# A change to a kernel

A Trainium2 kernel in raw Bass. Each change is traced through the code before it is run; then its result is given, and at the end why.

## The inputs

From the reference program:

~~~python
D_MODEL = 1024
BATCH = 1
SEQ = 256
DEPTH = 2
CHUNK = 64
N_A_LAYERS = DEPTH // 2
N_B_LAYERS = DEPTH - N_A_LAYERS
A_HEADS = 8
A_HEAD_K = 128
A_HEAD_V = 128
A_QK_WIDTH = A_HEADS * A_HEAD_K
A_V_WIDTH = A_HEADS * A_HEAD_V
A_CONV = 4
A_CONV_WIDTH = 2 * A_QK_WIDTH + A_V_WIDTH
A_IN_WIDTH = 2 * A_QK_WIDTH + 2 * A_V_WIDTH + 2 * A_HEADS
B_HEADS = 16
B_HEAD_DIM = 64
B_WIDTH = B_HEADS * B_HEAD_DIM
LEFT_CHUNKS = 8
BAND = (LEFT_CHUNKS + 1) * CHUNK
REL_CLIP = 256
FFN_DIM = 2816
FFN_CONV = 3
EPS = 1e-6
NEG_INF = -1e30
DEPTH_2 = 1
CTX_LEN = 256
GRID_W = 64
RET_HEADS = 4
RET_DK = 128
RET_DV = 128
RET_CHUNK = 128
RET_W = RET_HEADS * RET_DV
RET_SCALE = RET_DK ** -0.5
ATT_HEADS = 8
ATT_KV_HEADS = 2
ATT_GROUP = ATT_HEADS // ATT_KV_HEADS
ATT_HD = 64
ATT_W = ATT_HEADS * ATT_HD
ATT_SCALE = ATT_HD ** -0.5
Q_BLOCK = 128
MIX_W = RET_W + ATT_W
D_FF = 4 * D_MODEL
ROPE_BASE = 10000.0
RQ_OFF = 0
RK_OFF = RQ_OFF + RET_HEADS * RET_DK
RG_OFF = RV_OFF + RET_W
def setup_inputs(seed=0):
    out = dict(first_inputs(seed))
    for name, value in second_inputs(seed + 1).items():
        if name != "x":
            out[name + "_2"] = value
    return out
def setup_inputs(seed=0):
    import zlib
    import numpy as np
    out = dict(_drawn_inputs(seed))
    spreads = {}
    factors = {'a_out_norm': 4.377,
     'kv_norm': 8.0,
     'b_norm': 8.0,
     'b_rel_bias': 4.945,
     'f_norm': 2.922,
     'f_conv_b': 5.925,
     'final_norm': 2.784,
     'norm1_g_2': 8.0,
     'norm2_g_2': 8.0,
     'ret_gn_g_2': 8.0,
     'q_norm_g_2': 8.0,
     'k_norm_g_2': 8.0,
     'final_norm_g_2': 2.738}
    for name, (base, spread) in spreads.items():
        noise = np.random.default_rng([zlib.crc32(name.encode()), seed]).standard_normal(out[name].shape)
        drawn = base * np.exp(spread * noise) if base else spread * noise
        out[name] = jnp.asarray(drawn.astype(out[name].dtype))
    for name, factor in factors.items():
        out[name] = (out[name] * factor).astype(out[name].dtype)
    return out
~~~

## The kernel

This version passes the check below. Parts that the changes do not touch are left out, as marked.

~~~python
from contextlib import ExitStack, contextmanager
import numpy as np
import concourse.bass as bass
from concourse import mybir
F32 = mybir.dt.float32
F32R = mybir.dt.float32r
ALU = mybir.AluOpType
ACT = mybir.ActivationFunctionType
AX = mybir.AxisListType.X
P = 128
SEQ = 256
TT = SEQ // P
D = 1024
KD = D // P
EPS = 1e-6
# ... lines 16 to 30 left out
BLOCKS = {}
# ... lines 32 to 35 left out
    BLOCKS[_name] = (_n, _count)
# ... lines 37 to 62 left out
N_COLS = _c
CONSTS = {}
_c = 0
for _name, _count in (("ident", P), ("ones", P), ("tri", P), ("low", P), ("upT", P), ("join", 4 * P),
# ... lines 67 to 69 left out
N_CONSTS = _c
# ... lines 71 to 75 left out
    _c += _count
N_TABLES = _c
STAGED = {}
_s = 0
# ... lines 80 to 86 stand in the diff
SHIFTED = {n: i for i, n in enumerate(("ctx", "n1", "n2"))}
READY = {}
_c = 0
for _name in SCALED:
    READY[_name] = _c
    _c += 4
NORMED = {n: i for i, n in enumerate(("a", "ctx", "n1", "n2"))}
TAPS = {"up0": 0, "up1": 44}
DOWN_TURN_BANKS = (4, 6, 5, 7)
RES = {"down0": 4, "down1": 8, "x2": 10, "ff2": 14, "fin": 16}
PRODS = {"down0": 0, "down1": 22}
ACTS = {"down0": 0, "down1": 22, "ff2": 44}
AUX = 4
TOK_HEAD = [(16, 0), (20, 0), (8, 0), (12, 0), (16, 1), (20, 1)]
# ... lines 101 to 107 left out
class Steps:
    def __init__(self, eng, sem):
        self.eng, self.sem, self.n, self.base = eng, sem, 0, 0
    def put(self, ins):
        ins.then_inc(self.sem, 1)
        self.n += 1
        return self.n
    def wait(self, n):
        self.eng.wait_ge(self.sem, self.base + n)
    def do(self, ins):
        self.wait(self.put(ins))
# ... lines 119 to 126 left out
def turns(eng, count, body, steps=None, each=0, between=None, before_last=None):
    head = count % 4 or 4
    for j in range(head):
        body(0, j)
    if between:
        between()
    n = (count - head) // 4
    tail = 4 if n == 1 or before_last else 0
    n -= tail // 4
    if n > 0:
        with eng.Fori(0, n) as i:
            if steps is None:
                for j in range(4):
                    body(i, head + j)
            else:
                with steps.loop(i, n, 4 * each):
                    for j in range(4):
                        body(i, head + j)
    for j in range(count - tail, count) if count > head else ():
        if before_last and j == count - 1:
            before_last()
        body(0, j)
def one(m):
    return bass.ds(m, 1)
def build(nc, a, out):
    with ExitStack() as ctx:
        def sb(name, shape, dt=F32, where=ctx):
            return where.enter_context(nc.sbuf_tensor(name, shape, dt))
        def sem(name):
            return ctx.enter_context(nc.semaphore(name))
# ... lines 157 to 162 left out
        cols = sb("cols", [P, N_COLS])
        cst = sb("cst", [P, N_CONSTS])
        rows_a = sb("rows_a", [P, 152])
        stage = sb("stage", [P, 2, 2, SEQ])
        cv = sb("cv", [P, 2, 2, SEQ])
        gate1 = sb("gate1", [P, D])
        gate2 = sb("gate2", [P, D])
# ... lines 170 to 173 left out
        ssq = sb("ssq", [P, TT])
        ssq_part = sb("ssq_part", [P, TT])
        msq = sb("msq", [P, TT])
        rstd = sb("rstd", [P, TT])
        sqp = sb("sqp", [P, TT, 4])
        rd = sb("rd", [P, TT, SEQ])
        rdiag, rcol = rd[:, 0], rd[:, 1]
# ... lines 181 to 190 left out
        xn, xv, qk_t, rv, sg, aqkv, cakv = place(
# ... lines 192 to 216 left out
        with ExitStack() as s:
            sb("pad_m", [P, 2 * TT * D], where=s)
            baw = sb("baw", [P, KD, 16], where=s)
            baH = sb("baH", [P, KD, 16], F32R, where=s)
            baL = sb("baL", [P, KD, 16], F32R, where=s)
# ... lines 222 to 239 left out
        with ExitStack() as s:
# ... lines 241 to 243 left out
            rows_f = sb("rows_f", [P, D], where=s)
        with ExitStack() as s:
            p_b = sb("p_b", [P, 2, 4, 384], where=s)
            pT_b = sb("pT_b", [P, 2, 4, 384], where=s)
            kT = sb("kT", [P, KD, SEQ], where=s)
            qT = sb("qT", [P, KD, SEQ], where=s)
            vt = sb("vt", [P, TT, D], where=s)
            x2H = sb("x2H", [P, KD, SEQ], F32R, where=s)
            x2L = sb("x2L", [P, KD, SEQ], F32R, where=s)
# ... lines 253 to 259 stand in the diff
        early_in = sem("early_in")
        late_in = sem("late_in")
        final_in = sem("final_in")
        unit_in = [sem(f"unit_in{i}") for i in range(RAW)]
# ... lines 264 to 275 left out
        xn_done = sem("xn_done")
# ... lines 277 to 289 left out
        act_s = sem("act_s")
        dve_s = sem("dve_s")
        pool_s = sem("pool_s")
        c_ready = sem("c_ready")
        ba_done = sem("ba_done")
        ba_rows = sem("ba_rows")
        cond_ready = sem("cond_ready")
        cond_in = sem("cond_in")
# ... lines 298 to 304 left out
        g_dve = sem("g_dve")
        g_sum = sem("g_sum")
# ... lines 307 to 318 left out
        dg_pool = sem("dg_pool")
        diff_dve = sem("diff_dve")
        arg_pool = sem("arg_pool")
        row_pe = sem("row_pe")
# ... lines 323 to 392 left out
        K_ = {n: cst[:, o:o + c] for n, (o, c) in CONSTS.items()}
        ident = K_["ident"]
# ... lines 395 to 397 left out
        def _(sp):
            def unit(i, per, c, src, kk):
                if not (isinstance(i, int) and c < RAW):
                    sp.wait_ge(lo_done, i * per + (c - RAW + 1))
# ... lines 402 to 404 left out
                sp.dma_start(dst, src).then_inc(unit_in[c % RAW], 16)
            def feature_major(name, w, at):
                wk = w.rearrange("(k p) n -> p k n", p=P)
                def body(i, j):
                    for f in range(2):
                        unit(i, 8, U(name) + 2 * j + f, wk[:, :, bass.ds(at(i * 4 + j, f), P)], KD)
                turns(sp, BLOCKS[name][1], body)
            def token_major(name, w, c0, halves=(0, 1)):
                wk = w.rearrange("(k p) n -> p k n", p=P)
                def body(i, j):
# ... lines 415 to 417 left out
                turns(sp, BLOCKS[name][1], body)
            def win_units():
                wk = a["w_in_2"][0].rearrange("(k p) n -> p k n", p=P)
                c = U("win")
                for o, n in WIN:
                    kk = 1024 // n
                    for k in range(0, KD, kk):
                        unit(0, 8, c, wk[:, k:k + kk, o:o + n], kk)
                        c += 1
            def rows_of(name, w):
                wk = w.rearrange("(k p) n -> k p n", p=P)
                def body(i, j):
# ... lines 430 to 438 stand in the diff
            feature_major("up0", a["f_w_up"][0], lambda m, f: m * P + f * FF)
            rows_of("down0", a["f_w_down"][0])
            feature_major("k", a["w_kv"], lambda m, f: m * 256 + f * P)
            token_major("v", a["w_kv"], D)
            feature_major("q", a["b_w_q"][0], lambda m, f: m * 256 + f * P)
            token_major("wo_b", a["b_w_out"][0], 0)
            feature_major("up1", a["f_w_up"][1], lambda m, f: m * P + f * FF)
# ... lines 446 to 448 left out
            feature_major("ff1", a["w_ff1_2"][0], lambda m, f: m * 256 + f * P)
            rows_of("ff2", a["w_ff2_2"][0])
            for t in range(TT):
                sp.wait_ge(res_done, RES["fin"] - 1 + t)
                sp.dma_start(out[0, t * P:(t + 1) * P, :], h[:, t]).then_inc(out_done, 16)
            sp.wait_ge(out_done, 16 * TT)
        @block.tensor
        def _(pe):
            mm = nc.tensor.matmul
            def three(o, l, r, first, last, check=False):
                mm(o, l[0], r[0], start=first, stop=False, skip_group_check=check)
                mm(o, l[0], r[1], start=False, stop=False, skip_group_check=check)
                return mm(o, l[1], r[0], start=False, stop=last, skip_group_check=check)
            def bank(name, i, j):
                e = BANK[name] + j
                if not (isinstance(i, int) and e < 4):
# ... lines 465 to 468 left out
                return [w[:, c % SPLIT] for w in (wH, wL)]
            def row_scale(name):
                e = r_order.index(name)
# ... lines 472 to 479 stand in the diff
                    for f in range(2):
                        w = [y.rearrange("p (k n) -> p k n", k=KD) for y in w_unit(i, 8, U(name) + 2 * j + f)]
                        for k in range(KD):
                            if n and isinstance(i, int) and j == 0 and f == 0 and k % 2 == 0:
                                pe.wait_ge(x_ready, READY[n] + k // 2 + 1)
                            last = three(b[:, f * SEQ:(f + 1) * SEQ], [y[:, k] for y in w],
                                         [y[:, k] for y in x], k == 0, k == KD - 1)
# ... lines 487 to 493 stand in the diff
                        needs(g)
                    w = [y.rearrange("p (k n) -> p k n", k=4) for y in w_unit(i, 8, c + g)]
                    for t in range(TT):
                        for k in range(4):
                            last = three(b[:, t * 256:(t + 1) * 256],
# ... lines 499 to 502 left out
            def token_major(name, x, after=None, needs=None, halves=(0, 1)):
                def body(i, j):
                    token_block(bank(name, i, j), i, U(name) + 2 * j, x, needs if j == 0 else None, halves)
                    if after:
                        after(j)
                turns(pe, BLOCKS[name][1], body)
            def down(name, count):
                acc = [ps[AUX + 2 * t + c] for t in range(TT) for c in range(2)]
                def body(i, j):
# ... lines 512 to 541 left out
            def turn_rows(n, rows=xn):
                for t in range(TT):
                    pe.wait_ge(xn_done, 2 * NORMED[n] + t + 1)
# ... lines 545 to 549 left out
            def ready(n):
                pe.wait_ge(x_ready, READY[n] + 4)
            def gate_sums():
                pe.wait_ge(g_dve, 4)
# ... lines 554 to 556 left out
            def delta_front_pe():
                def query_sums():
                    pe.wait_ge(q_sq, 1)
                    pe.wait_ge(tok_act, 6)
                    for t in range(TT):
                        for n in range(8):
                            o = (8 * t + n) * 32
                            last = mm(ps[7][:, o:o + 32], tok[:, t, n], K_["ones"][:, 0:32], start=True, stop=True)
                    last.then_inc(q_ss, 1)
                def row(g):
                    pe.wait_ge(dg_pool, g + 1)
                    mm(ps[AUX + g][:], K_["ones"], dG[g].rearrange("p a b -> p (a b)"),
                       start=True, stop=True).then_inc(row_pe, 1)
                def to_tok(q):
                    if q < 4:
                        pe.wait_ge(mt_act, q + 1)
                    else:
                        pe.wait_ge(tok_act, q - 1)
                    f0, t = TOK_HEAD[q]
                    for f in range(4):
                        tr = nc.tensor.transpose(ps[TOK_BANK[q]][:, f * P:(f + 1) * P],
                                                 feat[:, f0 + f, t * P:(t + 1) * P], ident)
                    tr.then_inc(tok_pe, 1)
                def products(g, f0):
                    t, h0 = g // 2, 4 * (g % 2)
                    for x in range(4):
                        last = mm(ps[AUX + g][:, x * P:(x + 1) * P], feat[:, 8 + h0 + x, t * P:(t + 1) * P],
# ... lines 584 to 597 left out
                def turns_of(groups):
                    for g in groups:
                        pe.wait_ge(m_dve, g + 1)
                        turn(g, AUX + g).then_inc(mt_pe, 1)
# ... lines 602 to 719 left out
            def win_pe(X, C):
# ... lines 721 to 834 left out
                for u in (0, 1):
                    pe.wait_ge(x_ready, READY["n1"] + 2 * u + 2)
                    narrow(3, u, X).then_inc(unit_done, 1)
                for u in (2, 3):
                    wide((0, 3), u, X, 1 if u == 2 else None).then_inc(unit_done, 1)
                for u in (4, 5):
                    wide((1, 2), u, C)
                    wide((0, 3), u, X).then_inc(unit_done, 1)
                for u in range(6, 10):
                    wide((1, 2), u, X, 3 if u == 6 else None).then_inc(unit_done, 1)
                for u in range(10, 14):
                    wide((0, 3), u, C, 5 if u == 10 else None)
                    wide((1, 2), u, X, 7 if u == 10 else None).then_inc(unit_done, 1)
# ... lines 848 to 850 left out
                wide((0, 3), 14, X, 9).then_inc(unit_done, 1)
# ... lines 852 to 855 left out
                wide((0, 3), 15, X).then_inc(unit_done, 1)
# ... lines 857 to 859 left out
                wide((0, 3), 16, X).then_inc(unit_done, 1)
# ... lines 861 to 863 left out
                wide((0, 3), 17, X).then_inc(unit_done, 1)
                pe.wait_ge(m_tact, 1)
                narrow(1, 18, X).then_inc(unit_done, 1)
# ... lines 867 to 872 left out
                narrow(1, 19, X).then_inc(unit_done, 1)
# ... lines 874 to 881 left out
                narrow(1, 20, X).then_inc(unit_done, 1)
# ... lines 883 to 887 left out
                narrow(1, 21, X).then_inc(unit_done, 1)
# ... lines 889 to 899 left out
                att_turn(7)
                att_y(7)
                ret_turn(0)
# ... lines 903 to 921 stand in the diff
            feature_major("up0", Y, n="f0")
            down("down0", F_TILES)
            for b in range(4):
                pe.wait_ge(res_done, 2 * (b // 2) + 2)
                turn_pair(b, DOWN_TURN_BANKS[b])
            feature_major("k", X, n="kv")
            token_major("v", X)
            ready("q")
            feature_major("q", [x2H, x2L])
            band_pe()
            pe.wait_ge(y_ready, 8)
            token_major("wo_b", X, lambda j: turn_added("wo_b", j))
            feature_major("up1", Y, n="f1", between=lambda: turn_rows("ctx", ctx_in))
# ... lines 935 to 943 left out
        def _(act):
            st = Steps(act, act_s)
            fn = nc.scalar.activation
            def hi(i, per, c):
# ... lines 948 to 952 left out
                fn(wH[:, c % SPLIT], raw[:, c % RAW], ACT.Copy).then_inc(hi_done, 1)
# ... lines 954 to 956 left out
            def blocks(name, evacuate, after=None):
                def body(i, j):
                    act.wait_ge(unit_done, i * 8 + (U(name) + 2 * j + 2))
                    evacuate(i, j, ps[(BANK[name] + j) % 4]).then_inc(bank_free, 1)
                    ahead(i, U(name) + 2 * j)
                    if after:
                        after(i, j)
                turns(act, BLOCKS[name][1], body)
# ... lines 965 to 970 left out
            def added(name, n, gain, after=None):
                def part(j):
                    act.wait_ge(unstaged, STAGED[name] + j + 1)
                    for t in range(TT):
                        q = fn(xn[:, t, j * 256:(j + 1) * 256], h[:, t, j * 256:(j + 1) * 256], ACT.Square,
                               accum_out=sqp[:, t, j:j + 1])
                        if j == 3:
                            q.then_inc(sq_done, 1)
                for j in range(4):
# ... lines 980 to 986 left out
                    fn(stage[:, (STAGED[name] + j) % 2].rearrange("p a b -> p (a b)"), ps[(BANK[name] + j) % 4][:],
                       ACT.Copy).then_inc(bank_free, 1)
# ... lines 989 to 995 left out
            def projected(name, after=None):
# ... lines 997 to 1003 left out
                for t in range(TT):
                    fn(hf[:, t, 768:], h[:, t, 768:], ACT.Square, accum_out=ssq[:, t:t + 1]).then_inc(sq_done, 1)
            def staging(name, func=ACT.Copy, after=None, between=None, before=None, before_last=None):
                def body(i, j):
                    n = STAGED[name] + j
                    if before:
                        before(i, j)
                    act.wait_ge(unit_done, i * 8 + (U(name) + 2 * j + 2))
                    if not (isinstance(i, int) and n < 2):
                        act.wait_ge(unstaged, i * 4 + (n - 1))
                    b = ps[(BANK[name] + j) % 4]
                    fn(stage[:, n % 2].rearrange("p a b -> p (a b)"), b[:], func).then_inc(bank_free, 1)
                    ahead(i, U(name) + 2 * j)
                    if after:
                        after(i, j)
                turns(act, BLOCKS[name][1], body, between=between, before_last=before_last)
# ... lines 1020 to 1024 left out
            def first_tiles(name):
                def parts():
                    made(name, SPLIT - 1)
                    for m in range(SPLIT):
                        fn(aH[:, m], act_a[:, m], ACT.Copy).then_inc(a_hi, 1)
                return parts
            def down(name, count):
                def part(i, j):
                    m = j + SPLIT
                    act.wait_ge(unit_done, i * 4 + (U(name) + j + 1))
                    fn(aH[:, m % SPLIT], act_a[:, one(i * 4 + m)].rearrange("p a n -> p (a n)"),
                       ACT.Copy).then_inc(a_hi, 1)
                def body(i, j):
# ... lines 1038 to 1043 left out
            def squares(n, src, other=xn, after=None):
                for t in range(TT):
                    if after:
                        act.wait_ge(res_done, after(t))
                    fn(other[:, t], src[:, t], ACT.Square, accum_out=ssq[:, t:t + 1]).then_inc(sq_done, 1)
            def scaled(n, turn, gain, bias, oH, xv=xv, banks=(4, 5, 6, 7)):
# ... lines 1050 to 1059 left out
                for b in range(4):
# ... lines 1061 to 1068 left out
                    fn(oH[:, 2 * b:2 * b + 2], xv[:, 2 * b:2 * b + 2], ACT.Copy).then_inc(x_hi, 1)
# ... lines 1070 to 1073 left out
            def gates_act():
                act.wait_ge(g_dve, 1)
                ba = sm[:, 12:14, 0:16]
                fn(sm[:, 2, 0:16].rearrange("p (t n) -> p t n", t=TT), ba[:, :, 0:8], ACT.Exp, scale=-1.0)
                fn(sm[:, 14, 0:8], rows_a[:, 128:136], ACT.Exp)
                fn(sm[:, 15, 0:8], rows_a[:, 144:152], ACT.Exp).then_inc(g_act, 1)
                act.wait_ge(g_dve, 2)
                fn(sm[:, 4, 0:16], sm[:, 3, 0:16], ACT.Exp).then_inc(g_act, 1)
                act.wait_ge(g_dve, 3)
                fn(sm[:, 6], sm[:, 5], ACT.Ln).then_inc(g_act, 1)
            def query_squares():
                act.wait_ge(silu_done, 4)
                fn(q_sq_rows, feat[:, 0:8].rearrange("p h (t n) -> p h t n", t=TT), ACT.Square).then_inc(q_sq, 1)
            def delta_front_act():
                act.wait_ge(cond_in, 32)
                fn(gate1[:], gate1[:], ACT.Silu)
                fn(gate2[:], gate2[:], ACT.Silu).then_inc(cond_ready, 1)
                act.wait_ge(g_dve, 5)
# ... lines 1092 to 1107 left out
                def tok_rows(q):
                    f0, t = TOK_HEAD[q]
                    act.wait_ge(tok_pe, q + 1)
                    cp(tok[:, t, f0:f0 + 4].rearrange("p a b -> p (a b)"), ps[TOK_BANK[q]][:]).then_inc(tok_act, 1)
                def turned(g):
                    act.wait_ge(mt_pe, g + 1)
                    cp(MT[:, 4 * g:4 * g + 4].rearrange("p a b -> p (a b)"), ps[AUX + g][:]).then_inc(mt_act, 1)
# ... lines 1115 to 1156 left out
            def band_act():
                def exps(g):
                    b = g % 2
                    act.wait_ge(b_max, g + 1)
                    for x in range(4):
                        for t in range(TT):
                            c = slice(0, 256) if t else slice(256, 384)
                            e = fn(p_b[:, b, x, c], p_b[:, b, x, c], ACT.Exp, bias=st_b[:, b, 1, 2 * x + t:2 * x + t + 1],
                                   accum_out=st_b[:, b, 2, 2 * x + t:2 * x + t + 1])
# ... lines 1166 to 1181 left out
            def win_act():
# ... lines 1183 to 1203 left out
                def exps(i):
                    for t in range(TT):
                        c = 2 * (i % 2) + t
                        act.wait_ge(s_max, 2 * i + t + 1)
                        fn(ap_[:, i % 2, t], ps[ATT_PAIR[i % 2][t]][:], ACT.Exp, bias=st_p[:, 1, c:c + 1], scale=ATT_D ** -0.5,
                           accum_out=st_p[:, 2, c:c + 1]).then_inc(s_exp, 1)
# ... lines 1210 to 1275 left out
                act.wait_ge(res_done, RES["x2"])
# ... lines 1277 to 1331 left out
                ret_stats(0, "scale")
                probs_turned(7)
                ret_stats(1, "square")
                att_hi(7)
# ... lines 1336 to 1359 stand in the diff
            def ffn(l):
                up, down_ = f"up{l}", f"down{l}"
                if l == 1:
                    act.wait_ge(late_in, 64)
                    squares("ctx", ctx_in, xvc[:].rearrange("p (t k) n -> p t (k n)", t=TT))
# ... lines 1365 to 1369 left out
                def body(i, j):
# ... lines 1371 to 1375 left out
                    for f in range(2):
                        c = m + f * F_TILES
                        fn(cv[:, n % 2, f], stage[:, n % 2, f], ACT.Identity,
                           scale=cols[:, one(COLS[wname][0] + (F_TAPS - 1) * 2 * F_TILES + c)],
                           bias=cols[:, one(COLS[f"f_bias{l}"][0] + c)]).then_inc(tap_done, 1)
# ... lines 1381 to 1387 left out
            def part(c):
                for t in range(TT):
                    act.wait_ge(res_done, RES["down0"] - 4 + 2 * c + t + 1)
                    q = fn(xn[:, t, c * 512:(c + 1) * 512], h[:, t, c * 512:(c + 1) * 512], ACT.Square,
                           accum_out=sqp[:, t, c:c + 1])
# ... lines 1393 to 1402 left out
            act.wait_ge(rstd_done, STAT["kv"] + 1)
# ... lines 1404 to 1414 left out
            def two_norms(c):
                for src, mark, base, o, junk in ((h, res_done, RES["down1"] - 4, sqp, xn[:]),
                                                 (hf, hf_done, 0, sqf, xv[:].rearrange("p (t k) n -> p t (k n)", t=TT))):
                    for t in range(TT):
                        act.wait_ge(mark, base + 2 * c + t + 1)
                        q = fn(junk[:, t, c * 512:(c + 1) * 512], src[:, t, c * 512:(c + 1) * 512], ACT.Square, scale=D ** -0.5,
                               accum_out=o[:, t, c:c + 1])
# ... lines 1422 to 1427 left out
            scaled("n1", "n1", lambda k: gs1[:, k, 0:1], lambda k: modc[:, k, 0:1], xH)
            win_act()
            projected("wo_c")
            scaled("n2", "n2", lambda k: gs2[:, k:k + 1], lambda k: modc[:, 24 + k, 0:1], xH)
            staging("ff1", func=ACT.Relu, before_last=first_tiles("ff2"))
            down("ff2", FF2_TILES)
            squares("fin", h, after=lambda t: RES["ff2"] - 1 + t)
        @block.gpsimd
        def _(pool):
            def inverse_root(o, i):
                return nc.gpsimd.tensor_tensor(o, i, mhalf[:, 0:i.shape[1]], ALU.pow)
            nc.gpsimd.memset(mhalf[:], -0.5).then_inc(pool_s, 1)
            pool.wait_ge(pool_s, 1)
# ... lines 1441 to 1448 stand in the diff
                    fetched[0] += 1
                    if m >= MOD_RING:
                        pool.wait_ge(mod_used, mod_before(m - MOD_RING + 1))
                    pool.dma_start(mod_tile(m), a["w_mod_t"][m * P:(m + 1) * P, :]).then_inc(mod_in[m % MOD_RING], 16)
            fetched = [0]
            def gate_store(g):
                pool.wait_ge(gate_dve, g + 1)
                pool.dma_start(gate_hbm[g].rearrange("(p k) -> p k", p=P), gate_cols[:, g]).then_inc(gate_out, 16)
# ... lines 1457 to 1470 stand in the diff
                    ALU.mult).then_inc(dg_pool, 1)
            pool.wait_ge(silu_done, 8)
            mod_fetch(0)
            eye, band8, eye8 = (cst[:, CONSTS[n][0]:CONSTS[n][0] + CONSTS[n][1]] for n in ("ident", "band8", "eye8"))
# ... lines 1475 to 1479 left out
            for g in range(4):
                part = slice(4 * g, 4 * g + 4)
                pool.wait_ge(arg_dve, g + 1)
                ptt(AT[:, part], AT[:, part], four_of(cst[:, CONSTS["upT"][0]:CONSTS["upT"][0] + P]), ALU.add).then_inc(arg_pool, 1)
# ... lines 1484 to 1488 left out
            inverse_root(r32[:, 2, 16:32], r32[:, 2, 0:16]).then_inc(pw_out, 1)
# ... lines 1490 to 1499 left out
            for t in range(TT):
                z = zs[:, t].rearrange("p (a b) -> p a b", a=8)
                ptt(z, z, rows_a[:, 0:128].unsqueeze(1).broadcast_to([P, 8, 128]), ALU.mult).then_inc(scan_pool, 1)
                mod_fetch((12, 18)[t])
            for t in range(TT):
                pool.wait_ge(pw_in, 2 + t)
                inverse_root(r32[:, 1, 8 * t:8 * t + 8], r32[:, 0, 8 * t:8 * t + 8]).then_inc(pw_out, 1)
# ... lines 1507 to 1517 left out
            pool.dma_start(row_f1[:], a["rows_c"][:, 0:1024].partition_broadcast(P).rearrange("p a n -> p (a n)")).then_inc(late_in, 16)
            pool.dma_start(ctx_in[:], a["ctx_2"].rearrange("o (t p) d -> p (o t) d", p=P)).then_inc(late_in, 16)
            pool.dma_start(tb[:], a["tables"]).then_inc(late_in, 16)
            pool.dma_start(rows_c[:], a["rows_c"][:, 1024:1664].partition_broadcast(P).rearrange("p a n -> p (a n)")).then_inc(late_in, 16)
            norm("f1")
            norm("ctx")
            pool.wait_ge(x_ready, READY["ctx"] + 4)
            mod_fetch(56, 40)
            pool.wait_ge(ms_done, STAT["n1"] + 1)
            inverse_root(r4[:].rearrange("p a t -> p (a t)"), q4[:].rearrange("p a t -> p (a t)")).then_inc(rstd_done, 2)
# ... lines 1528 to 1532 left out
            for t in range(TT):
                pool.wait_ge(pw_in, 5 + t)
                inverse_root(st_a[:, t, 1, 0:8], st_a[:, t, 0, 0:8]).then_inc(pw_out, 1)
            gate_load(0, gate2)
            pool.wait_ge(pw_in, 7)
            inverse_root(st_r[:, 3, 0:4], st_r[:, 2, 0:4]).then_inc(pw_out, 1)
# ... lines 1539 to 1543 left out
            inverse_root(st_r[:, 3, 4:8], st_r[:, 2, 4:8]).then_inc(pw_out, 1)
# ... lines 1545 to 1550 left out
            pool.dma_start(rows_f[:], a["rows_c"][:, 1664:2688].partition_broadcast(P).rearrange("p a n -> p (a n)")).then_inc(final_in, 16)
            norm("fin")
        @block.vector
        def _(dve):
            st = Steps(dve, dve_s)
            tt = nc.vector.tensor_tensor
            ts = nc.vector.tensor_scalar
# ... lines 1558 to 1564 left out
            def rest(o, x, hi):
                return tt(o, x, hi.bitcast(F32), ALU.subtract)
            def lo(i, per, c):
# ... lines 1568 to 1570 left out
                rest(wL[:, c % SPLIT], raw[:, c % RAW], wH[:, c % SPLIT]).then_inc(lo_done, 1)
# ... lines 1572 to 1586 left out
            def blocks(name, before=None, each=0, before_last=None, after=None, between=None):
                def body(i, j):
                    if before:
                        before(i, j)
                    ahead(i, U(name) + 2 * j)
                    if after:
                        after(j)
                turns(dve, BLOCKS[name][1], body, st, each, before_last=before_last, between=between)
            def free(name, i, j):
                dve.wait_ge(bank_free, i * 4 + (BANK[name] + j + 1))
            def normed(n, src, o=None):
                dve.wait_ge(sq_done, 2 * STAT[n] + 2)
                if n == "n2":
                    st.do(tt(ssq[:], ssq[:], ssq_part[:], ALU.add))
                ts(msq[:], ssq[:], 1.0 / D, EPS, ALU.mult, ALU.add).then_inc(ms_done, 1)
                dve.wait_ge(rstd_done, STAT[n] + 1)
                for t in range(TT):
                    if o is None:
                        ts(xn[:, t], src[:, t], rstd[:, t:t + 1], None, ALU.mult).then_inc(xn_done, 1)
                    else:
                        o(t)
# ... lines 1608 to 1613 left out
            def scaled(n, turn, gain, bias, oH, oL, xv=xv, banks=(4, 5, 6, 7)):
# ... lines 1615 to 1625 left out
                for b in range(4):
                    dve.wait_ge(x_hi, 4 * e + b + 1)
                    rest(oL[:, 2 * b:2 * b + 2], xv[:, 2 * b:2 * b + 2], oH[:, 2 * b:2 * b + 2]).then_inc(x_ready, 1)
            def first_tiles(name):
                def parts():
                    for m in range(SPLIT):
                        dve.wait_ge(a_hi, ACTS[name] + m + 1)
                        rest(aL[:, m], act_a[:, m], aH[:, m]).then_inc(a_lo, 1)
                return parts
            def down(name, count, gate=None):
                def body(i, j):
# ... lines 1637 to 1672 left out
            def residual(name, gate=None, after=None):
                def body(i, j):
# ... lines 1675 to 1685 left out
            def added(name, n, gain, after=None):
                for j in range(4):
# ... lines 1688 to 1691 left out
                    tt(hc, hc, stage[:, (STAGED[name] + j) % 2], ALU.add).then_inc(unstaged, 1)
# ... lines 1693 to 1703 left out
            def mean_square(n, parts):
                dve.wait_ge(sq_done, 2 * STAT[n] + 2)
                st.do(nc.vector.tensor_reduce(ssq_part[:], sqp[:, :, 0:parts], AX, ALU.add))
                ts(msq[:], ssq_part[:], 1.0 / D, EPS, ALU.mult, ALU.add).then_inc(ms_done, 1)
            def scale_diagonal(n):
                dve.wait_ge(rstd_done, STAT[n] + 1)
                for t in range(TT):
                    ts(rdiag[:, t * P:(t + 1) * P], ident, rstd[:, t:t + 1], None, ALU.mult).then_inc(r_dve, 1)
# ... lines 1712 to 1716 left out
            def gates():
                ba = sm[:, 12:14, 0:16]
                v = lambda k: sm[:, k, 0:16].rearrange("p (t n) -> p t n", t=TT)
                nc.vector.tensor_copy(ba, ps[AUX + 1][:, 0:32].rearrange("p (t n) -> p t n", t=TT)).then_inc(g_dve, 1)
                dve.wait_ge(g_dve, 1)
                st.do(tt(v(1), ba[:, :, 8:16], rep(rows_a[:, 136:144], TT), ALU.add))
                st.do(ts(sm[:, 3, 0:16], sm[:, 1, 0:16], -1.0, None, ALU.mult))
                tt(sm[:, 3, 0:16], sm[:, 3, 0:16], sm[:, 1, 0:16], ALU.min).then_inc(g_dve, 1)
                dve.wait_ge(g_act, 1)
                st.do(ts(sm[:, 2, 0:16], sm[:, 2, 0:16], 1.0, None, ALU.add))
                st.do(nc.vector.reciprocal(sm[:, 0, 0:16], sm[:, 2, 0:16]))
                st.do(ts(sm[:, 4, 16:24], sm[:, 15, 0:8], -1.0, None, ALU.mult))
                dve.wait_ge(g_act, 2)
                ts(sm[:, 5], sm[:, 4], 1.0, None, ALU.add).then_inc(g_dve, 1)
                dve.wait_ge(g_dve, 3)
                st.do(ts(sm[:, 7], sm[:, 5], 1.0, None, ALU.is_equal))
                st.do(stt(sm[:, 9], sm[:, 5], -1.0, sm[:, 7], ALU.add, ALU.add))
                st.do(nc.vector.reciprocal(sm[:, 9], sm[:, 9]))
                dve.wait_ge(g_act, 3)
                st.do(tt(sm[:, 8], sm[:, 6], sm[:, 7], ALU.add))
                st.do(tt(sm[:, 8], sm[:, 8], sm[:, 4], ALU.mult))
                st.do(tt(sm[:, 8], sm[:, 8], sm[:, 9], ALU.mult))
                st.put(nc.vector.tensor_copy(lg[:], sm[:, 8, 16:24]))
                st.do(stt(sm[:, 1, 0:16], sm[:, 1, 0:16], 0.0, sm[:, 8, 0:16], ALU.max, ALU.add))
                stt(v(10), v(1), -1.0, rep(sm[:, 14, 0:8], TT), ALU.mult, ALU.mult).then_inc(g_dve, 1)
# ... lines 1742 to 1744 left out
            def gate_sums():
                dve.wait_ge(g_sum, 1)
                st.do(nc.vector.tensor_copy(sm[:, 16, 0:16], ps[7][:, 0:16]))
                tt(sm[:, 18, 0:8], ps[7][:, 16:24], sm[:, 16, 0:8], ALU.subtract).then_inc(g_dve, 1)
            def delta_front():
# ... lines 1750 to 1795 left out
                for g in range(4):
                    q4 = slice(4 * g, 4 * g + 4)
                    dve.wait_ge(row_pe, g + 1)
                    tt(AT[:, q4], four(ps[AUX + g][:]), bc(gc[:, q4], P), ALU.subtract).then_inc(diff_dve, 1)
# ... lines 1800 to 1820 left out
                for g in range(4):
                    q4 = slice(4 * g, 4 * g + 4)
                    dve.wait_ge(kq_pe, g + 1)
                    tt(AT[:, q4], four(ps[AUX + g][:]), AT[:, q4], ALU.mult).then_inc(at_dve, 1)
                ahead(0, U("z") + 6)
            def delta():
                dve.wait_ge(cond_ready, 1)
                for e, l in enumerate(LEVELS):
# ... lines 1829 to 1831 left out
                    for g in range(4):
                        q4 = slice(4 * g, 4 * g + 4)
                        dve.wait_ge(dbl_pe, 8 * e + g + 1)
                        if final:
                            tt(P_[:, q4], four(ps[AUX + g][:]), rep(join[:, e], 4), ALU.mult).then_inc(dbl_dve, 1)
# ... lines 1837 to 1893 left out
            def band():
                def maxima(g):
# ... lines 1896 to 1908 left out
                    ts(st_b[:, b, 1], st_b[:, b, 0], -1.0, None, ALU.mult).then_inc(b_max, 1)
# ... lines 1910 to 1930 left out
            def win_dve():
# ... lines 1932 to 1937 left out
                def key_squares():
                    dve.wait_ge(bank_free, bw + 2)
                    for t in range(TT):
# ... lines 1941 to 1945 left out
                        st.put(last) if t == 0 else last.then_inc(pw_in, 1)
                def query_squares(t):
# ... lines 1948 to 1951 left out
                    ts(st_a[:, t, 0, 0:8], st_a[:, t, 0, 0:8], 1.0 / ATT_D, EPS, ALU.mult, ALU.add).then_inc(pw_in, 1)
# ... lines 1953 to 1991 left out
                def rotate(first, t, count):
                    x = qk_t[:, t, first:first + 512].rearrange("p (n c) -> p n c", n=4)
                    x1, x2 = x[:, :, 0:64], x[:, :, 64:]
# ... lines 1995 to 2001 left out
                    tt(x2, x2, w, ALU.add).then_inc(m_rope, 1)
# ... lines 2003 to 2008 left out
                def maxima(i):
                    for t in range(TT):
# ... lines 2011 to 2013 left out
                        ts(st_p[:, 1, c:c + 1], st_p[:, 0, c:c + 1], -ATT_D ** -0.5, None, ALU.mult).then_inc(s_max, 1)
                def probabilities(i):
                    for t in range(TT):
# ... lines 2017 to 2020 left out
                        ts(w, w, st_p[:, 0, c:c + 1], None, ALU.mult).then_inc(s_prob, 1)
# ... lines 2022 to 2024 left out
                def att_lo(i):
                    r, k = 64 * (i // 2 % 2), 4 + i // 4 + 2 * (i % 2)
                    dve.wait_ge(y_hi, ATT_Y + i + 1)
                    rest(zL[r:r + 64, k], ps[ATT_PAIR[i % 2][0]][r:r + 64, 0:SEQ], zH[r:r + 64, k]).then_inc(y_ready, 1)
# ... lines 2029 to 2048 left out
                def ret_stats(part, step):
                    c = slice(4 * part, 4 * part + 4)
                    if step == "mean":
                        dve.wait_ge(gn_act[part], 1)
                        ts(st_r[:, 0, c], st_r[:, 0, c], -1.0 / HK, None, ALU.mult).then_inc(gn_dve[part], 1)
                    elif step == "variance":
                        dve.wait_ge(gn_act[part], 2)
                        ts(st_r[:, 2, c], st_r[:, 1, c], 1.0 / HK, EPS, ALU.mult, ALU.add).then_inc(pw_in, 1)
# ... lines 2057 to 2070 left out
                for t in range(TT):
                    ts(h[:, t], hf[:, t], r4[:, 0, t:t + 1], None, ALU.mult).then_inc(res_done, 1)
# ... lines 2073 to 2161 left out
                ret_lo(0)
                ret_lo(1)
            def by_tiles(gate):
                return gate[:].rearrange("p (n k) -> p k n", k=KD)
# ... lines 2166 to 2184 stand in the diff
                    st.put(tt(modc[:, 0:16, v], modc[:, 0:16, v], col("b_mod", 0, 16), ALU.add))
                st.wait(st.n)
                st.put(stt(gs1[:], modc[:, 8:16], 1.0, bc(col("norm1", 0, 8), 2), ALU.add, ALU.mult))
            def modulation_rest():
# ... lines 2189 to 2191 left out
                st.put(stt(gs2[:], modc[:, 32:40, 0], 1.0, col("norm2", 0, 8), ALU.add, ALU.mult))
            def last_gate():
                dve.wait_ge(mod_used, mod_before(MOD_TILES))
                tt(gate_cols[:, 1], modc[:, 40:48, 0], col("b_mod", 40, 8), ALU.add).then_inc(gate_dve, 1)
# ... lines 2196 to 2201 stand in the diff
                        dve.wait_ge(silu_done, i * 4 + (j - 1))
                    m = i * 4 + j
                    marks = [0, 0]
                    for d in range(taps):
                        for f in range(2):
                            o, x = cv[:, n % 2, f], stage[:, n % 2, f]
                            w = cols[:, one(COLS[wname][0] + (taps - 1 - d) * tiles + nextto(m, f))]
                            if d == 0:
                                marks[f] = st.put(ts(o, x, w, None, ALU.mult))
                                continue
                            st.wait(marks[f])
                            c = stt(o[:, d:], x[:, 0:SEQ - d], w, o[:, d:], ALU.mult, ALU.add)
                            if d == taps - 1 and f == 1:
                                c.then_inc(unstaged, 1)
                            else:
# ... lines 2217 to 2223 stand in the diff
            added("wo_a", "f0", lambda k: col("f_norm0", k), after=lambda j: mod_sums(1 if j < 3 else 0))
            def ffn(l):
                up, wname, si = f"up{l}", f"f_conv{l}", 12 + 22 * l
                row_scale(up)
# ... lines 2228 to 2232 left out
                def body(i, j):
# ... lines 2234 to 2256 left out
                    elif l == 1:
                        normed("ctx", ctx_in, lambda t: ts(ctx_in[:, t], ctx_in[:, t], rstd[:, t:t + 1], None,
                                                           ALU.mult).then_inc(xn_done, 1))
# ... lines 2260 to 2292 left out
            def final(row):
                def o(t):
                    stt(h[:, t], h[:, t], rstd[:, t:t + 1], row[:], ALU.mult, ALU.mult).then_inc(res_done, 1)
                return o
            dve.wait_ge(sq_done, 2 * STAT["n1"] + 2)
            st.put(stt(q4[:, 0], sqp[:, :, 0], EPS, sqp[:, :, 1], ALU.add, ALU.add))
            st.do(tt(q4[:, 1], sqf[:, :, 0], sqf[:, :, 1], ALU.add))
            stt(q4[:, 1], q4[:, 0], EPS, q4[:, 1], ALU.mult, ALU.add).then_inc(ms_done, 2)
            dve.wait_ge(rstd_done, STAT["n1"] + 1)
            for t in range(TT):
                ts(xn[:, t], hf[:, t], r4[:, 1, t:t + 1], None, ALU.mult).then_inc(xn_done, 1)
# ... lines 2304 to 2307 left out
            dve.wait_ge(res_done, RES["x2"])
# ... lines 2309 to 2376 left out
~~~

## The check

Each version is built for the chip and then run in the instruction-level simulator with its race detector on. The run must end, and the outputs must be finite and agree with the reference within bounds. A version can fail by a data race, a semaphore race, a deadlock, NaN or inf, wrong values, a read of memory that it has not written, or a refusal by the build. The simulator fills memory that was never written with NaN and refuses most reads of bytes that still belong to an earlier tile.

## Change 1, to the kernel above

~~~diff
--- before.py
+++ after.py
@@ -80,7 +80,7 @@
 for _name in ("qkv", "wo_a", "up0", "wo_b", "up1", "wo_c", "ff1"):
     STAGED[_name] = _s
     _s += BLOCKS[_name][1]
-STAT = {n: i for i, n in enumerate(("a", "f0", "kv", "f1", "ctx", "x2", "n1", "n2", "fin"))}
+STAT = {n: i for i, n in enumerate(("f0", "kv", "f1", "ctx", "x2", "n1", "n2", "fin"))}
 TURN = {n: i for i, n in enumerate(("a", "f0", "kv", "f1", "ctx", "n1", "n2"))}
 SCALED = {n: i for i, n in enumerate(("a", "f0", "kv", "q", "f1", "ctx", "n1", "n2"))}
 GAINED = {n: i for i, n in enumerate(("a", "f0", "kv", "q", "f1"))}
@@ -253,7 +253,12 @@
             slab = sb("slab", [P, B_HEADS, SEQ], where=s)
             st_b = sb("st_b", [P, 2, 3, 8], where=s)
         ps = [ctx.enter_context(nc.psum_tensor(f"ps{b}", [P, 512], F32)) for b in range(8)]
-        x_in = sem("x_in")
+        x_in = [sem(f"x_in{t}") for t in range(TT)]
+        ident_in = sem("ident_in")
+        cols_in = sem("cols_in")
+        first_sq = sem("first_sq")
+        first_ms = sem("first_ms")
+        first_root = sem("first_root")
         consts_in = sem("consts_in")
         slab_in = sem("slab_in")
         slab_masked = sem("slab_masked")
@@ -430,9 +435,8 @@
                     unit(i, 4, U(name) + j,
                          wk[one(i * 4 + j)].rearrange("a p n -> p (a n)"), 1)
                 turns(sp, 2 * BLOCKS[name][1], body)
-            sp.dma_start(h[:], a["x"].rearrange("o (t p) d -> p (o t) d", p=P)).then_inc(x_in, 16)
-            sp.dma_start(cst[:], a["consts"]).then_inc(consts_in, 16)
-            sp.dma_start(cols[:], a["cols"]).then_inc(consts_in, 16)
+            for t in range(TT):
+                sp.dma_start(h[:, t], a["x"][0, t * P:(t + 1) * P, :]).then_inc(x_in[t], 16)
             feature_major("qkv", a["a_w_in"][0], lambda m, f: m * 256 + f * P)
             token_major("z", a["a_w_in"][0], 3 * D)
             token_major("wo_a", a["a_w_out"][0], 0)
@@ -472,8 +476,10 @@
                 pe.wait_ge(bank_free, BANK[name])
                 pe.wait_ge(r_dve, 2 * e + 2)
                 mm(ps[(BANK[name] + 3) % 4][:, 0:SEQ], K_["ones"], rdiag[:], start=True, stop=True).then_inc(r_pe, 1)
-            def feature_major(name, x, between=None, n=None):
+            def feature_major(name, x, between=None, n=None, ahead_of=None, before_last=None):
                 def body(i, j):
+                    if ahead_of and isinstance(i, int):
+                        ahead_of(j)
                     if name in r_order and j == 3:
                         pe.wait_ge(r_done, r_order.index(name) + 1)
                     b = bank(name, i, j)
@@ -487,7 +493,7 @@
                         last.then_inc(unit_done, 1)
                     if name in r_order and isinstance(i, int) and j == 0:
                         row_scale(name)
-                turns(pe, BLOCKS[name][1], body, between=between)
+                turns(pe, BLOCKS[name][1], body, between=between, before_last=before_last)
             def token_block(b, i, c, x, needs=None, halves=(0, 1)):
                 for g, s in enumerate(halves):
                     if needs:
@@ -903,19 +909,21 @@
                 ret_turn(1)
             X, Y = [xH, xL], [yH, yL]
             X, Y = [xH, xL], [yH, yL]
-            pe.wait_ge(consts_in, 48)
+            pe.wait_ge(ident_in, 16)
             turn_rows("a")
-            ready("a")
-            pe.wait_ge(c_ready, 1)
-            for k in range(KD):
-                last = three(ps[AUX][0:16, 0:SEQ], [baH[:, k], baL[:, k]], [y[:, k] for y in X], k == 0, k == KD - 1)
-            last.then_inc(ba_done, 1)
-            pe.wait_ge(ba_rows, 1)
-            for t in range(TT):
-                last = nc.tensor.transpose(ps[AUX + 1][:, 16 * t:16 * t + 16], stage[0:16, 0, 0, t * P:(t + 1) * P],
-                                           ident[0:16, 0:16])
-            last.then_inc(ba_done, 1)
-            feature_major("qkv", X, between=gate_sums)
+            def beta_product(j):
+                if j == 3:
+                    pe.wait_ge(c_ready, 1)
+                    for k in range(KD):
+                        last = three(ps[AUX][0:16, 0:SEQ], [baH[:, k], baL[:, k]], [y[:, k] for y in X], k == 0, k == KD - 1)
+                    last.then_inc(ba_done, 1)
+            def beta_turn():
+                pe.wait_ge(ba_rows, 1)
+                for t in range(TT):
+                    last = nc.tensor.transpose(ps[AUX + 1][:, 16 * t:16 * t + 16], rdiag[0:16, t * P:(t + 1) * P], ident[0:16, 0:16])
+                last.then_inc(ba_done, 1)
+            feature_major("qkv", X, n="a", between=beta_turn, ahead_of=beta_product, before_last=gate_sums)
+            pe.wait_ge(consts_in, 32)
             delta_front_pe()
             delta_pe()
             token_major("wo_a", X, lambda j: turn_added("wo_a", j), needs=lambda g: pe.wait_ge(y_ready, 2 * g + 2))
@@ -1336,24 +1344,27 @@
                 ret_stats(1, "scale")
                 ret_hi(0)
                 ret_hi(1)
-            act.dma_start(rows_a[:], a["rows_a"].partition_broadcast(P).rearrange("p a n -> p (a n)")).then_inc(consts_in, 16)
-            act.dma_start(baw[:], a["a_w_in"][0].rearrange("(k p) n -> p k n", p=P)[:, :, 4 * D:4 * D + 16]).then_inc(early_in, 16)
-            act.wait_ge(x_in, 16)
-            squares("a", h)
-            act.wait_ge(consts_in, 48)
-            act.wait_ge(early_in, 16)
-            st.put(fn(baH[:], baw[:], ACT.Copy))
+            act.dma_start(cst[:, 0:P], a["consts"][:, 0:P]).then_inc(ident_in, 16)
+            act.dma_start(cols[:], a["cols"]).then_inc(cols_in, 16)
+            for t in range(TT):
+                act.wait_ge(x_in[t], 16)
+                fn(xn[:, t], h[:, t], ACT.Square, accum_out=ssq[:, t:t + 1]).then_inc(first_sq, 1)
             hi(0, 0, 0)
+            act.wait_ge(cols_in, 16)
             scaled("a", "a", lambda k: col("a_norm", k), no, xH)
             hi(0, 0, 1)
             hi(0, 0, 2)
             hi(0, 0, 3)
-            gates_act()
+            act.wait_ge(early_in, 16)
+            st.put(fn(baH[:], baw[:], ACT.Copy))
+            def beta_act():
+                act.wait_ge(consts_in, 32)
+                gates_act()
             def silu_a(i, j):
                 n = STAGED["qkv"] + j
                 act.wait_ge(unstaged, i * 4 + (n + 1))
                 fn(feat[:, bass.ds((i * 4 + j) * 2, 2)], cv[:, n % 2], ACT.Silu).then_inc(silu_done, 1)
-            staging("qkv", after=silu_a, before_last=query_squares)
+            staging("qkv", after=silu_a, between=beta_act, before_last=query_squares)
             delta_front_act()
             delta_act()
             added("wo_a", "f0", lambda k: col("f_norm0", k))
@@ -1441,8 +1452,6 @@
             def norm(n):
                 pool.wait_ge(ms_done, STAT[n] + 1)
                 inverse_root(rstd[:], msq[:]).then_inc(rstd_done, 1)
-            for x, o in (("c_2", gate1), ("c_ctx_2", gate2)):
-                pool.dma_start(o[:], a[x].partition_broadcast(P).rearrange("p a n -> p (a n)")).then_inc(cond_in, 16)
             def mod_fetch(products, tiles=MOD_LATE):
                 while fetched[0] < tiles and (fetched[0] < MOD_RING or mod_before(fetched[0] - MOD_RING + 1) <= products):
                     m = fetched[0]
@@ -1457,14 +1466,22 @@
             def gate_load(g, o):
                 pool.wait_ge(gate_out, 16 * g + 16)
                 pool.dma_start(o[:], gate_hbm[g:g + 1].partition_broadcast(P).rearrange("p a n -> p (a n)")).then_inc(gate_in, 16)
-            norm("a")
+            for t in range(TT):
+                pool.wait_ge(first_ms, t + 1)
+                inverse_root(rstd[:, t:t + 1], msq[:, t:t + 1]).then_inc(first_root, 1)
+            pool.dma_start(baw[:], a["a_w_in"][0].rearrange("(k p) n -> p k n", p=P)[:, :, 4 * D:4 * D + 16]).then_inc(early_in, 16)
+            pool.dma_start(rows_a[:], a["rows_a"].partition_broadcast(P).rearrange("p a n -> p (a n)")).then_inc(consts_in, 16)
+            pool.dma_start(cst[:, P:], a["consts"][:, P:]).then_inc(consts_in, 16)
+            for x, o in (("c_2", gate1), ("c_ctx_2", gate2)):
+                pool.dma_start(o[:], a[x].partition_broadcast(P).rearrange("p a n -> p (a n)")).then_inc(cond_in, 16)
             def wide(x, n):
                 return x.unsqueeze(2).broadcast_to([x.shape[0], x.shape[1], n])
             def four_of(x):
                 return x.unsqueeze(1).broadcast_to([x.shape[0], 4, x.shape[1]])
             ptt = nc.gpsimd.tensor_tensor
             g_, beta, ke = sm[:, 10, 0:16], sm[:, 0, 0:16], sm[:, 19, 0:16]
-            pool.wait_ge(consts_in, 48)
+            pool.wait_ge(ident_in, 16)
+            pool.wait_ge(consts_in, 32)
             pool.wait_ge(g_dve, 4)
             for g in range(4):
                 ptt(dG[g], four_of(cst[:, CONSTS["tri"][0]:CONSTS["tri"][0] + P]), wide(g_[:, 4 * g:4 * g + 4], P),
@@ -2166,19 +2183,28 @@
             def table(name, t=None):
                 o, n = TABLES[name]
                 return tb[:, o:o + n] if t is None else tb[:, o + t * n // 2:o + (t + 1) * n // 2]
-            dve.wait_ge(x_in, 16)
-            normed("a", h)
-            dve.wait_ge(act_s, 1)
-            rest(baL[:], baw[:], baH[:]).then_inc(c_ready, 1)
+            for t in range(TT):
+                c = slice(t, t + 1)
+                dve.wait_ge(first_sq, t + 1)
+                ts(msq[:, c], ssq[:, c], 1.0 / D, EPS, ALU.mult, ALU.add).then_inc(first_ms, 1)
+                dve.wait_ge(first_root, t + 1)
+                ts(xn[:, t], h[:, t], rstd[:, c], None, ALU.mult).then_inc(xn_done, 1)
             lo(0, 0, 0)
+            dve.wait_ge(cols_in, 16)
             scaled("a", "a", lambda k: col("a_norm", k), None, xH, xL)
             lo(0, 0, 1)
             lo(0, 0, 2)
             lo(0, 0, 3)
-            dve.wait_ge(ba_done, 1)
-            nc.vector.tensor_copy(stage[0:16, 0, 0], ps[AUX][0:16, 0:SEQ]).then_inc(ba_rows, 1)
-            dve.wait_ge(ba_done, 2)
-            gates()
+            dve.wait_ge(act_s, 1)
+            rest(baL[:], baw[:], baH[:]).then_inc(c_ready, 1)
+            def beta_dve():
+                dve.wait_ge(ba_done, 2)
+                dve.wait_ge(consts_in, 32)
+                gates()
+            def beta_copy(j):
+                if j == 3:
+                    dve.wait_ge(ba_done, 1)
+                    nc.vector.tensor_copy(rdiag[0:16, :], ps[AUX][0:16, 0:SEQ]).then_inc(ba_rows, 1)
             def modulation():
                 dve.wait_ge(mod_used, 32)
                 for v in range(2):
@@ -2196,6 +2222,8 @@
             def conv(name, taps, tiles, nextto):
                 wname = "a_conv"
                 def body(i, j):
+                    if isinstance(i, int):
+                        beta_copy(j)
                     free(name, i, j)
                     n = STAGED[name] + j
                     if not (isinstance(i, int) and j < 2):
@@ -2217,7 +2245,7 @@
                                 marks[f] = st.put(c)
                 return body, 2 * taps - 1
             body, each = conv("qkv", A_TAPS, QKV_TILES, lambda m, f: m * 2 + f)
-            blocks("qkv", body, each, between=gate_sums)
+            blocks("qkv", body, each, between=beta_dve, before_last=gate_sums)
             delta_front()
             delta()
             mod_sums(5)
~~~

### Trace

**Step 1. The hunks.**
- STAT loses "a", so every later index drops by one; `sq_done`, `ms_done` and `rstd_done` are affected.
- `x_in` becomes two semaphores. `ident_in`, `cols_in`, `first_sq`, `first_ms` and `first_root` are new.
- SP loads `h` in two halves. `cst` and `cols` leave SP.
- PE `feature_major` gains `ahead_of` and `before_last`.
- PE start: waits `ident_in`. The beta product (ps[4]) moves to qkv j=3, the beta transpose (ps[5], from `rdiag`) follows the head, and `gate_sums` (ps[7]) precedes the last block. `consts_in` 32 comes after.
- ACT: loads `cst[:, 0:P]` and `cols`, squares per t, makes `baH` after `scaled`, and runs `gates_act` after the head.
- Pool: the "a" root per column; then DMAs of `baw`, `rows_a`, `cst[:, P:]`, `gate1` and `gate2`.
- DVE: statistics per column, `c_ready` after `scaled`, `beta_copy` into `rdiag`, `gates` between, `gate_sums` before the last block.

**Step 2. Counts after STAT shrinks.** Are the removed increments exactly those of one entry? "a" formerly gave two `sq_done`, one `ms_done` and one `rstd_done`. All four now go to the `first_*` semaphores. "f0" becomes 0 and "kv" becomes 1, so `act.wait_ge(rstd_done, STAT["kv"] + 1)` is 2, after f0 and kv. `NORMED` keeps "a", and DVE still adds two `xn_done`, so `turn_rows("a")` waits 1, 2. The counts agree.

**Step 3. First statistics.** For t=0, ACT waits `x_in[0]` 16, writes junk `xn[:, 0]` and `ssq[:, 0:1]`, giving `first_sq` 1. DVE waits 1, writes `msq[:, 0:1]`, giving `first_ms` 1. Pool waits 1 and writes `rstd[:, 0:1]` with `mhalf[:, 0:1]`, giving `first_root` 1; DVE waits for that before scaling `xn[:, 0]`. For t=1 the values are 2. Each semaphore has one incrementing engine. DVE's read of `h` is ordered through ACT's wait. Pool operands are in SBUF. The chain closes the junk-write against scaled-write hazard on `xn` as well.

**Step 4. Split `cst`.** "ident" is first in CONSTS, so columns 0:P are exactly it. `rows_a` and `cst[:, P:]` give 32 on `consts_in`, and every wait is for the full 32, so no partial count is trusted. Does anything read the tail of `cst` early? PE's `gate_sums` runs before PE's own wait, but it waits `g_dve` 4, and DVE reaches that only inside `gates()`, after `dve.wait_ge(consts_in, 32)`. Pool waits for 32 itself, as does ACT's `beta_act`. DVE never waits `ident_in`, but it waits `ba_done` from PE, which did. `cols` is waited for on ACT and DVE before `scaled`.

**Step 5. `baw`, `baH`, `baL`.** Pool issues `baw` after `first_root`; ACT waits `early_in` 16, then puts `baH`. DVE waits `act_s` 1, writes `baL` and raises `c_ready`; PE waits 1. Does `act_s` 1 still mean `baH`? It did when this put came first. Now `scaled("a", ...)` runs before it, and part of its ACT body is left out. No printed line of it uses `st`; a hidden `st.put` there would let this wait pass early. That cannot be settled on the printed lines.

`baH` and `baL` now live until qkv j=3, while silu writes `feat`. The placement of `feat` is left out too. The matrices follow `pad_m` in their own stack; no printed overlap exists.

**Step 6. Loop counts.** With 24 tiles in pairs, qkv has 12 blocks: head 0..3. ACT already had `before_last`, so n=(12-4)//4=2 minus 1 gives one loop trip (j 4..7) and a tail of 8..11. PE and DVE now take the same form. In the tail i=0 is an int and j is 8..11, so `m = i * 4 + j` is 8..11. The hooks test `j == 3`, so do they fire twice? No, only in the head. Conv waits `silu_done` j-1 = 7..10. Its puts per body are 2+5 = 7 = `2 * taps - 1`; `beta_copy` adds none to `st`, and `gates` and `gate_sums` stand outside the loop.

**Step 7. Deadlock around j=3.** PE's beta product at j=3 waits only `c_ready`, which DVE raised before `blocks`. The product gives `ba_done` 1. DVE finishes j=2, takes `beta_copy(3)`, then `ba_rows` 1, then the j=3 conv. ACT's silu for j=3 gets `unstaged` 4 and ACT enters `gates_act`, waiting `g_dve` 1. PE's `beta_turn` needs `ba_rows` and gives `ba_done` 2. DVE's `beta_dve` then runs `gates`, alternating `g_dve` 1..4 with `g_act` 1..3. Pool has already issued the `consts_in` DMAs. No cycle appears.

**Step 8. Around the last block.** PE, after j=10, waits `g_dve` 4 and gives `g_sum` 1. DVE, after j=10, waits `g_sum` 1; PE needs nothing from DVE's j=11 for it. ACT's `query_squares` needs its own `silu_done` 4. All proceed.

**Step 9. PSUM.** "a" turns use banks 4 to 7. PE's j=0 waits `x_ready` 1..4 before finishing, so the readers of those banks are done before ps[4] is rewritten at j=3. qkv uses banks 0 to 3, and each group is closed between bodies, so the beta groups share no bank with an open group. DVE reads ps[4] after `ba_done` 1 and ps[5] after 2. Can `query_sums` overwrite ps[7] before DVE reads it? PE waits `tok_act` 6, and ACT raises `tok_act` after `act.wait_ge(g_dve, 5)`, which DVE's `gate_sums` raises with that very read. Closed. By the Trainium skill's PSUM page, different engines must not meet on one bank and quadrant; these waits keep them apart.

**Step 10. `rdiag`.** DVE writes `rdiag[0:16, :]`; PE reads it after `ba_rows`. Its next printed writer is `scale_diagonal`, on DVE after `ba_done` 2, so PE's read is over. The transpose of [16, 128] with a 16×16 identity gives [128, 16], a legal shape in ps[5].

**Step 11. Remaining.** `gate1` and `gate2` load later, and ACT still waits `cond_in` 32. `baw` on Pool's queue has 8 × 128 runs of 64 bytes, a small descriptor count.

**Step 12. Weighing.** No printed line yields a fault. The riskiest access is `baL`'s read of `baH` behind `act_s` 1: on the printed lines, `st.put(fn(baH...))` is the increment that meets it. The hidden ACT `scaled` lines, then the hidden `feat` placement, are the remaining exposure; either would show as a race. The forecast is a pass.

Verdict before the run: it passes the check (chance of passing: 75 in 100).

### Result

The version failed with a data race.

~~~text
PsumBankConflict: PSUM bank conflict (core 0): PE WRITE(ps7) and the earlier DVE READ(ps7) both use PSUM bank 7, partitions 0-31, and nothing orders them: the earlier instruction is DVE instruction #146 and engine PE is only synchronized with DVE instructions through #135.
Prior Instruction I-8484 : DVE TensorCopy wait:S[g_sum]>=1 out=[dt.float32@sm_set+384:[[576, 128], [1, 16]]] in=[dt.float32@ps7_set:[[512, 128], [1, 16]]]  update:S[dve_s]++1
Current Instruction I-1450 :  PE Matmult wait:S[dg_pool]>=4 out=[dt.float32@ps7_set:[[512, 128], [1, 512]]] in=[dt.float32@zs_set+1536:[[2048, 128], [1, 512]], dt.float32@cst_set+128:[[1177, 128], [1, 128]]] start_tensor_calc=True stop_tensor_calc=True tile_size=(128, 128) tile_position=(0, 0)  update:S[row_pe]++1
~~~

## Trying a fix

The message pairs PE's write of ps7, waiting `dg_pool` 4, with DVE's earlier `tensor_copy` of ps7, waiting `g_sum` 1. They are `row(3)`, whose bank is `AUX + 3`, and the first read in DVE's `gate_sums`. Pool needs only `g_dve` 4 for `dG`, and DVE's sums raise 5, so `dg_pool` 4 proves nothing about them.

Moving `gate_sums` from `between` to `before_last` set it off: eight blocks used to follow it, with later `unstaged` and `bank_free` counts likely ordering PE behind the reads; now one follows. Step 9 closed ps7 only for `query_sums`.

PE must wait for `g_dve` 5: its second read follows the copy's `st.do`, so both are covered. Before `delta_front_pe()`, one wait serves every ps7 writer there.

~~~diff
--- before.py
+++ after.py
@@ -925,4 +925,5 @@
             feature_major("qkv", X, n="a", between=beta_turn, ahead_of=beta_product, before_last=gate_sums)
             pe.wait_ge(consts_in, 32)
+            pe.wait_ge(g_dve, 5)
             delta_front_pe()
             delta_pe()
~~~

`g_dve` 5 is raised after both ps7 reads, so `row(3)` and later writers follow them. DVE needs only `g_sum`, which PE gives before its last qkv block, so the wait closes no cycle. Banks 4 and 5 are already covered by `ba_rows` and `g_dve` 4. The remaining risk is a second fault in left-out lines of `delta_front`, where readers of the sums may have relied on their earlier place. Chance of passing: 80 in 100.

The patched version passed the check.

The pass bears out the cause: with `g_dve` 5 awaited, no conflict on ps7 or later fault appeared, though the patched version was not run on a chip. The patch cures the fault but adds more order than needed: all of `delta_front_pe()` now waits, including rows on banks 4 to 6, which need no order behind the sums. A wait in `row` for its last group would be narrower. The account of earlier cover guesses at left-out lines, as its "likely" admits.

## Why change 1 failed

The rule is on the Trainium skill's PSUM page: a TensorE write against a VectorE read on one bank and quadrant at the same time raises a hardware error, and the sums could be lost. Before the change the later blocks likely gave the cover, block 11 at the latest: it needs block 7's bank, which ACT frees after `unstaged` 6, so conv 5 and the sums before it were over. A chip would be exposed if they met in time, or if the write came before the reads (not run).

The trace in hindsight. Step 9 went wrong. It asked "Can `query_sums` overwrite ps[7] before DVE reads it?", closed that through `tok_act` 6, and concluded "these waits keep them apart". It took `query_sums` for the only later writer of ps7. `row` stands directly after it, and `ps[AUX + g]` at g=3 is the same bank. Step 8 looked at the moved `gate_sums` only for deadlock. It never asked which later blocks had ordered PE behind its reads.

Following `dg_pool` back to Pool's wait would have shown it. Step 4 had even noted that DVE reaches `g_dve` 4 inside `gates()`, which comes before `gate_sums`.

Step 12 ranked `baL`'s read of `baH` as the riskiest access; the message does not concern it. Its "No printed line yields a fault" was false too, and so was placing the remaining exposure in hidden lines: `row`, `gate_sums` and Pool's wait are all printed.

To carry over. When a read of a PSUM bank is moved later, list every later access to that bank and quadrant on the other engines, index arithmetic included. Check that each is ordered after the last read, by its own wait or an earlier one on its engine, directly or through a third engine. A semaphore value from the step before that read does not cover it.
